# A change to a kernel

A Trainium2 kernel in raw Bass. Each change is traced through the code before it is run; then its result is given, and at the end why.

## The inputs

From the reference program:

~~~python
D_MODEL = 1024
BATCH = 1
SEQ = 128
DEPTH = 2
DEC_BATCH = 1
DEC_SEQ = 128
PAST_LEN = 128
F32 = jnp.float32
GRID_W = 64
HEAD_DIM = 64
HEADS_PER_GROUP = D_MODEL // (4 * HEAD_DIM)
MIX_WIDTH = 4 * HEADS_PER_GROUP * HEAD_DIM
WIN_HEADS = HEADS_PER_GROUP
WIN_KV_HEADS = WIN_HEADS // 2
WINDOW = 128
BLOCK = 128
DIFF_HEADS = HEADS_PER_GROUP
DIFF_HALF = HEAD_DIM // 2
MLA_HEADS = HEADS_PER_GROUP
MLA_Q_RANK = 3 * D_MODEL // 16
MLA_KV_RANK = D_MODEL // 8
MLA_NOPE = HEAD_DIM
MLA_ROPE = HEAD_DIM // 2
MLA_VDIM = HEAD_DIM
NA_HEADS = HEADS_PER_GROUP
NA_ROWS = 8
NA_COLS = 16
D_FF = ((8 * D_MODEL // 3 + 127) // 128) * 128
N_EXPERTS = 8
TOP_K = 2
D_FF_EXPERT = 7 * D_MODEL // 2
ROPE_THETA = 10000.0
EPS = 1e-6
NEG_INF = -1e30
DENSE_KEY_LIMIT = 2048
Q_BLOCK = 128
IN_WIDTH = sum(IN_SIZES)
kernel_name = 'hybrid_diffusion_parallel_heads_step'
~~~

The reference program's inputs, by name, type and shape:

~~~text
x_prompt: float32 [1, 128, 1024]
x_sample: float32 [1, 128, 1024]
cache_win_k: float32 [1, 2, 2, 128, 64]
cache_win_v: float32 [1, 2, 2, 128, 64]
cache_diff_k: float32 [1, 2, 4, 128, 64]
cache_diff_v: float32 [1, 2, 4, 128, 64]
cache_mla_ckv: float32 [1, 2, 128, 128]
cache_mla_kpe: float32 [1, 2, 128, 32]
cache_na_k: float32 [1, 2, 4, 128, 64]
cache_na_v: float32 [1, 2, 4, 128, 64]
c: float32 [1, 1024]
c_ctx: float32 [1024]
w_ada: float32 [2, 1024, 6144]
b_ada: float32 [2, 6144]
norm_mix_pre: float32 [2, 1024]
norm_mix_post: float32 [2, 1024]
norm_ffn_pre: float32 [2, 1024]
norm_ffn_post: float32 [2, 1024]
w_in: float32 [2, 1024, 2400]
w_o: float32 [2, 1024, 1024]
win_sink: float32 [2, 4]
diff_lq1: float32 [2, 32]
diff_lk1: float32 [2, 32]
diff_lq2: float32 [2, 32]
diff_lk2: float32 [2, 32]
diff_subln: float32 [2, 64]
mla_q_norm: float32 [2, 192]
mla_kv_norm: float32 [2, 128]
mla_wuq: float32 [2, 192, 384]
mla_wukv: float32 [2, 128, 512]
na_rpb: float32 [2, 4, 15, 31]
ffn_w_gate: float32 [1, 1024, 2816]
ffn_w_up: float32 [1, 1024, 2816]
ffn_w_down: float32 [1, 2816, 1024]
moe_router: float32 [1, 1024, 8]
moe_w_gate: float32 [1, 8, 1024, 3584]
moe_w_up: float32 [1, 8, 1024, 3584]
moe_w_down: float32 [1, 8, 3584, 1024]
~~~

## The kernel

This version passes the check below. Parts that the changes do not touch are left out, as marked.

~~~python
import math
from contextlib import ExitStack
import numpy as np
import concourse.bass as bass
from concourse import mybir
F32 = mybir.dt.float32
F32R = mybir.dt.float32r
I32 = mybir.dt.int32
ALU = mybir.AluOpType
ACT = mybir.ActivationFunctionType
AX = mybir.AxisListType.X
P = 128
D = 1024
KT = D // P
DEPTH = 2
EPS = 1e-6
GRID_W = 64
HD = 64
NA_COLS = 16
RPB_R, RPB_C = 15, 31
IN_W = 2400
FF = 2816
NE = 8
# ... lines 24 to 29 left out
NWIN = IN_W // WIN_N
NFF = FF // 256
NJ = FE // 512
CAP = P
# ... lines 34 to 40 stand in the diff
O_COL = {"A": 0, "B0": 256, "B1": 384, "C": 512, "D": 768}
K_WK, K_DK, K_NK, K_CKV, K_KPE, K_N = 0, 128, 384, 640, 768, 800
V_W, V_D, V_N, V_ALL = 0, 128, 384, 640
R_SINK, R_LAM, R_SUB, R_QN, R_KVN, R_N = 0, 4, 132, 196, 388, 516
ITEMS = ["A", "B0", "B1", "D", "C"]
FIRST = [["A", "B0", "B1", "D", "K", "C1"], ["A", "B0", "B1", "D", "Dc", "K", "BM", "C1"]]
LATER = ["C2", "C5", "C3", "C4"]
PREP = [FIRST[0] + LATER, FIRST[1] + LATER]
PREP_BANK = [{"A": 0, "B0": 2, "B1": 4, "D": 0, "K": 2, "C1": 4},
             {"A": 1, "B0": 3, "B1": 5, "D": 1, "Dc": 3, "K": 5, "BM": 1, "C1": 3}]
SCALE = {"A": HD ** -0.5, "B0": 32 ** -0.5, "B1": 32 ** -0.5, "D": HD ** -0.5, "C": 96 ** -0.5}
def constants():
    c = np.zeros((P, C_N), np.float32)
    i = np.arange(P)
    c[:, C_ID:C_ID + P] = np.eye(P)
    c[:, C_UP:C_UP + P] = i[:, None] < i[None, :]
    c[:, C_ONE:C_ONE + P] = 1.0
    c[:, C_IOTA:C_IOTA + P] = i[None, :]
# ... lines 59 to 61 left out
    start = np.clip(qc - NA_COLS // 2, 0, GRID_W - NA_COLS)
    c[:, C_MASK:C_MASK + P] = np.where((kc >= start) & (kc < start + NA_COLS), 0.0, -1e30)
    for width, cc, sc in ((64, C_COS64, C_SIN64), (32, C_COS32, C_SIN32)):
        h = width // 2
        inv = np.float32(10000.0) ** (-np.arange(0, h, 2, dtype=np.float32) / np.float32(h))
        for half, pos in ((0, i // GRID_W), (1, i % GRID_W)):
            ang = pos.astype(np.float32)[:, None] * inv[None, :]
            o = half * h
            c[:, cc + o:cc + o + h] = np.concatenate([np.cos(ang), np.cos(ang)], 1)
            c[:, sc + o:sc + o + h] = np.concatenate([-np.sin(ang), np.sin(ang)], 1)
    c[:, C_REV8:C_REV8 + 8] = 8 - np.arange(8)
# ... lines 73 to 78 stand in the diff
    ffn = [("ffn", 0, n) for n in range(3 * NFF)]
    def ada(l, *ns):
        return [("ada", l, n) for n in ns]
    for l in range(DEPTH):
# ... lines 83 to 136 left out
    return bass.AP(tensor=src.tensor, offset=l * n, ap=[[0, parts], [1, n]])
def program(nc, ins, outs):
# ... lines 139 to 142 left out
    with ExitStack() as ctx:
        def sb(name, shape, dt=F32):
            return ctx.enter_context(nc.sbuf_tensor(name, shape, dt))
        def sem(name):
            return ctx.enter_context(nc.semaphore(name))
        raw = sb("raw", [P, NRAW, UNIT])
        w_hi = sb("w_hi", [P, NSPL - 1, UNIT], F32R)
        w_lo = sb("w_lo", [P, NSPL - 1, UNIT], F32R)
        REGION = 11904
        region_at = nc.sbuf_base
        region = sb("region", [P, REGION])
        def region_r(name, o, shape):
            return nc.alloc_sbuf_tensor_at(name, shape, F32R, offset=region_at + 4 * o)
        y_hi, y_lo = region_r("y_hi", 5120, [P, D]), region_r("y_lo", 9216, [P, D])
        back = region_r("back", 8704, [P, 2, P])
        w_hi4, w_lo4 = region_r("w_hi4", 2048, [P, UNIT]), region_r("w_lo4", 5120, [P, UNIT])
        cst = sb("cst", [P, C_N])
        x = sb("x", [P, 2, D])
        xn = sb("xn", [P, 2, D])
        x_hi_at = nc.sbuf_base
        x_hi = sb("x_hi", [P, 2, D], F32R)
        probs_all = nc.alloc_sbuf_tensor_at("probs", [P, 2, 2, 4, 256], F32, offset=x_hi_at)
        x_lo = sb("x_lo", [P, 2, D], F32R)
        cond = sb("cond", [P, KT, 2, CG])
        mrow = sb("mrow", [P, 2, 512])
        mod = sb("mod", [P, DEPTH, 6, KT, 2])
        mtmp = sb("mtmp", [P, KT, 2])
        bcol = sb("bcol", [P, DEPTH, 6, KT])
        gcol = sb("gcol", [P, 4, DEPTH, KT])
        stat = sb("stat", [P, 144])
        par = sb("par", [P, R_N])
        small = sb("small", [P, 256])
        otmp = sb("otmp", [P, 256])
        sm = sb("sm", [P, 2, 32])
        lam = sb("lam", [P, 8])
        qz_at = nc.sbuf_base
        qz = sb("qz", [P, 6, 2, 4, P])
        w_hi3 = nc.alloc_sbuf_tensor_at("w_hi3", [P, UNIT], F32R, offset=qz_at)
        w_lo3 = nc.alloc_sbuf_tensor_at("w_lo3", [P, UNIT], F32R, offset=qz_at + 4 * UNIT)
        h_hi = sb("h_hi", [P, 512], F32R)
        h_lo = sb("h_lo", [P, 512], F32R)
# ... lines 184 to 189 stand in the diff
        o2 = o1 + 3072
        v_mla = [region[:, o2 + 256 * s:o2 + 256 + 512 * s] for s in range(2)]
        bm = region[:, o2 + 768:o2 + 1280]
        vcache = region[:, o2 + 1280:o2 + 1280 + V_ALL]
        o3 = o2 + 1280 + V_ALL
        kcache = region[:, o3:o3 + K_N]
        wuq = region[:, o3 + K_N:o3 + K_N + 768]
        wukv = region[:, o3 + K_N + 768:o3 + K_N + 1280]
# ... lines 198 to 200 left out
        hT = [region[:, D * s:D * (s + 1)] for s in range(2)]
        hrow = [region[:, 2048 + D * s:2048 + D * (s + 1)] for s in range(2)]
        sil = region[:, 4096:4608]
        hid = region[:, 4608:5120]
        acc = [region[:, 6144 + D * s:6144 + D * (s + 1)] for s in range(2)]
# ... lines 206 to 211 stand in the diff
        kp4 = [xn[:, 0, 384:512], xn[:, 1, 0:128], xn[:, 1, 128:256]]
        rows_c = region[0:16, 9000:9128]
        rows_s = region[0:16, 9128:9256]
        rows_g = region[0:64, 9256:9384]
        rows_b = region[0:96, 9384:9512]
        junk = region[:, 4096:5120]
        ps = ctx.enter_context(nc.psum_tensor("ps", [P, 8, 512], F32))
        def ident(n=P):
            return cst[0:n, C_ID:C_ID + n]
        def h_of(l, which):
            return hT if which else hTn
        raw_in = [sem(f"raw_in{i}") for i in range(NRAW)]
        hi_done, lo_done, hi_used, used = sem("hi_done"), sem("lo_done"), sem("unit_hi_used"), sem("unit_used")
        in_cst, in_c, in_g = sem("in_cst"), sem("in_c"), sem("in_g")
        in_x = [sem("in_x0"), sem("in_x1")]
        in_rtr = sem("in_rtr")
        in_layer = [sem("in_layer0"), sem("in_layer1")]
        cond_T, cond_ready = sem("cond_T"), sem("cond_ready")
        col_T = sem("col_T")
        qz_zero, cond_silu, init_T, init_cols = sem("qz_zero"), sem("cond_silu"), sem("init_T"), sem("init_cols")
        ada_used, row_evac, mod_ready = sem("ada_unit_used"), sem("row_evac"), sem("mod_ready")
        win_mm0, y_mm0 = sem("win_s0_done"), sem("y_s0_done")
        nsq, nrs, nxn, nT, nhi, nlo = (sem(n) for n in ("norm_sq", "norm_rstd", "norm_rows", "norm_T", "norm_hi", "norm_lo"))
        nh = [sem("norm_h_half0"), sem("norm_h_half1")]
        win_evac = [sem("win_evac0"), sem("win_evac1")]
        roped, kp4_ready = sem("roped"), [sem("kp4_ready0"), sem("kp4_ready1")]
        csq, crs = sem("c_sq"), sem("c_rstd")
        cnorm = sem("c_norm")
        m_done = sem("moe_done")
        qr_ready = sem("qr_ready")
        prep_mm = [sem("prep_mm0"), sem("prep_mm1")]
        prep_evac = [sem("prep_evac0"), sem("prep_evac1")]
        scores, sm_bias, probs_ready, diff_ready, pT, pt_evac, o_mm, o_evac = (sem(n) for n in ("scores", "softmax_bias", "probs_ready", "maps_subtracted", "probs_T", "probs_T_evac", "o_mm", "o_evac"))
        sink_d, sink_e = sem("sink_arg"), sem("sink_exp")
        lam_s, lam_e = sem("lam_sums"), sem("lam_exp")
        dsq, drs, o_ready, oT, o_hi, o_lo = (sem(n) for n in ("diff_sq", "diff_rstd", "o_ready", "o_T", "o_hi", "o_lo"))
        psq, prs, gb, gbs, x_upd = (sem(n) for n in ("post_sq", "post_rstd", "gate_bcast", "gate_bcast_sbuf", "x_updated"))
        f_sil, f_h, f_T, f_hi, f_lo = (sem(n) for n in ("ffn_silu", "ffn_h", "ffn_hT", "ffn_h_hi", "ffn_h_lo"))
        r_mm, r_rowT, r_row, r_diff, r_exp, r_pos, r_ready = (sem(n) for n in ("rt_logits", "rt_rows", "rt_rows_evac", "rt_diff", "rt_exp", "rt_pos", "rt_ready"))
# ... lines 251 to 256 stand in the diff
        NOUT = 8 * 16
        N_LAYER = (6 + 2 + 6 + 8 + 4) * 16
        def row_ps(m):
            return ps[:, row_bank(m), :]
# ... lines 261 to 266 left out
        def prep_copies(s, step, b):
# ... lines 268 to 281 left out
            if step == "D":
                return halves(QZ["D"], 0) + [pairs("D", ps[:, b, 256:512].rearrange("p (r k) -> p r k", r=2), 0)]
            if step == "Dc":
                return [pairs("D", ps[:, b, 0:256].rearrange("p (r k) -> p r k", r=2), P)]
# ... lines 286 to 333 left out
        def _(sp):
# ... lines 335 to 385 left out
            def moe_pass(p):
# ... lines 387 to 389 left out
                def expert(e, first):
                    for k, w in ((0, mwg), (2, mwu)):
                        for h in range(2):
                            if first:
                                slot_free(raw_of(b + k + h))
                            else:
                                free(7 * e, b + k + h)
                            moe_gu(raw_of(b + k + h) % NRAW, w, e, 0, h)
                    def block(j, first):
                        for k, w in ((0, mwg), (2, mwu)):
                            for h in range(2):
                                c = b + 4 + k + h
                                if first:
                                    slot_free(raw_of(c))
                                else:
                                    free(7 * e + (j - 1), c)
                                moe_gu(raw_of(c) % NRAW, w, e, j, h)
                        for h in range(2):
                            c = b + 8 + h
                            if first:
                                slot_free(raw_of(c))
                            else:
                                free(7 * e + (j - 1), c)
                            moe_d(raw_of(c) % NRAW, e, j - 1, h)
                    if first:
                        block(1, True)
                    with sp.Fori(2 if first else 1, NJ) as j:
                        block(j, False)
                    for h in range(2):
                        free(7 * e, b + 40 + h)
                        moe_d(raw_of(b + 40 + h) % NRAW, e, NJ - 1, h)
# ... lines 421 to 435 left out
        def _(pool):
            steps = [0]
            def link(i):
                steps[0] += 1
                i.then_inc(pool_step, 1)
                pool.wait_ge(pool_step, steps[0])
            pool.dma_start(rows_c[0:8, :], c_ctx.rearrange("(k n) -> k n", k=KT)).then_inc(in_c, 16)
            pool.dma_start(rows_c[8:16, :], c_lat[0].rearrange("(k n) -> k n", k=KT)).then_inc(in_c, 16)
            pool.dma_start(cst[:, :], consts).then_inc(in_cst, 16)
            pool.dma_start(x[:, 0, :], x_prompt[0]).then_inc(in_x[0], 16)
            pool.dma_start(x[:, 1, :], x_sample[0]).then_inc(in_x[1], 16)
            for i, v in enumerate((n_mix_pre, n_mix_post, n_ffn_pre, n_ffn_post)):
                pool.dma_start(rows_g[16 * i:16 * i + 16, :], v.rearrange("l (k n) -> (l k) n", k=KT)).then_inc(in_g, 16)
            pool.dma_start(rows_b, b_ada.rearrange("l (k n) -> (l k) n", n=P)).then_inc(in_g, 16)
            def rstd(dst, ssq, eps, done):
                n = ssq.shape[-1]
                link(pool.tensor_scalar(ssq, ssq, eps, None, ALU.add))
                pool.tensor_tensor(dst, ssq, cst[:, C_NEGH:C_NEGH + 1].to_broadcast([P, n]), ALU.pow).then_inc(done, 1)
# ... lines 454 to 469 left out
            def layer_loads(l):
# ... lines 471 to 493 left out
                for qr in range(2):
                    for kr in range(2):
                        first = (l * 4 * RPB_R + kr - qr + 7) * RPB_C - (GRID_W - 1) + NA_COLS - 1
# ... lines 497 to 507 left out
            for l in range(DEPTH):
# ... lines 509 to 515 left out
                for s in range(2):
# ... lines 517 to 519 left out
                    link(pool.tensor_scalar(stat[:, o + 2:o + 3], stat[:, o:o + 1], 1.0 / QR, EPS, ALU.mult, ALU.add))
                    link(pool.tensor_scalar(stat[:, o + 3:o + 4], stat[:, o + 1:o + 2], 1.0 / P, EPS, ALU.mult, ALU.add))
                    pool.tensor_tensor(stat[:, o + 4:o + 6], stat[:, o + 2:o + 4],
                                       cst[:, C_NEGH:C_NEGH + 1].to_broadcast([P, 2]), ALU.pow).then_inc(crs, 1)
# ... lines 524 to 535 left out
                    post_rstd(l, 0, s)
                    norm_rstd(l, 1, s)
                if l == 0:
                    layer_loads(1)
                    for s in range(2):
# ... lines 541 to 546 stand in the diff
        def _(act):
            split = [0]
            def hi(t, c):
                r = raw_of(c)
# ... lines 551 to 554 left out
                act.activation(split_hi(c, slice(0, width(c))), raw[:, r % NRAW, 0:width(c)], ACT.Copy).then_inc(hi_done, 1)
            def split_to(end):
                for u in range(split[0], end):
                    hi(0, u)
                split[0] = max(split[0], end)
            steps = [0]
            def link(i):
                steps[0] += 1
                i.then_inc(act_step, 1)
                act.wait_ge(act_step, steps[0])
            act.wait_ge(in_c, 32)
            act.activation(rows_s, rows_c, ACT.Silu).then_inc(cond_silu, 1)
            def rows(l, k):
# ... lines 568 to 571 left out
                act.activation(mrow[:, m % 2, :], row_ps(m), ACT.Copy).then_inc(row_evac, 1)
# ... lines 573 to 579 left out
            def norm_scale(l, which, s):
                q = 4 * l + 2 * which + s
                act.wait_ge(nrs, q + 1)
                for h in range(2):
                    act.activation(xn[:, s, 512 * h:512 * h + 512], x[:, s, 512 * h:512 * h + 512], ACT.Copy,
                                   scale=stat[:, 3 * q + 2:3 * q + 3]).then_inc(nxn, 1)
            def norm_h(l, which, s):
# ... lines 587 to 590 left out
                for k in range(4, KT):
                    src, scale = ps[:, T_bank(l, which, s) + 1, P * (k - 4):P * (k - 4) + P], mod[:, l, 3 * which + 1, k, s:s + 1]
                    if q < 2:
                        src, scale = h[:, P * k:P * k + P], 1.0
                    last = act.activation(h[:, P * k:P * k + P], src, ACT.Identity, bias=mod[:, l, 3 * which, k, s:s + 1], scale=scale)
                last.then_inc(nh[1], 1)
            def norm_hi(l, which, s):
                q = 4 * l + 2 * which + s
                for h in range(2):
                    act.wait_ge(nh[h], q + 1)
                    act.activation(x_hi[:, s, 512 * h:512 * h + 512], h_of(l, which)[s][:, 512 * h:512 * h + 512],
                                   ACT.Copy).then_inc(nhi, 1)
# ... lines 603 to 609 left out
            def exps(l, i):
# ... lines 611 to 614 left out
                for h in range(4):
                    src = probs(i)[:, h, 0:nk] if biased else score_view(s)[:, h, :]
                    last = act.activation(probs(i)[:, h, 0:nk], src, ACT.Exp, bias=sm[:, s, 4 + h:5 + h],
                                          scale=1.0 if biased else SCALE[it], accum_out=sm[:, s, 8 + h:9 + h])
# ... lines 619 to 644 left out
            def gate_rows(l, which, s, n, b):
                act.wait_ge(gb, 2 * (4 * l + 2 * which + s) + n + 1)
                act.activation(xn[:, s, 512 * n:512 * n + 512], ps[:, b, :], ACT.Copy).then_inc(gbs, 1)
            def ffn():
# ... lines 649 to 651 left out
                def h_round(f):
                    act.wait_ge(f_T, f + 1)
                    act.activation(h_hi[:, :], ps[:, 0, :], ACT.Copy).then_inc(f_hi, 1)
# ... lines 655 to 674 left out
            def route():
                for s in range(2):
                    act.wait_ge(r_rowT, s + 1)
                    act.activation(hrow[s].rearrange("p (a b) -> p a b", a=2), ps[:, 4 * s:4 * s + 2, :], ACT.Copy).then_inc(r_row, 1)
# ... lines 679 to 683 left out
                act.activation(rt[:, 11, 8:10], rt[:, 11, 6:8], ACT.Exp).then_inc(r_exp, 1)
                act.activation(rt[:, 9, 0:1], rt[:, 11, 6:7], ACT.Copy).then_inc(m_sil, 1)
            def gathered_hi(n):
                act.wait_ge(m_gath, n + 1)
                act.activation(x_hi[:, 0, :].rearrange("p (a b) -> p a b", a=2), ps[:, 4:6, :], ACT.Copy).then_inc(m_xhi, 1)
            def moe(p):
                b = MOE_U + 42 * NE * p
                def silu(gu_end):
                    act.wait_ge(used, gu_end)
                    act.activation(sil, ps[:, 6, :], ACT.Silu).then_inc(m_sil, 1)
# ... lines 694 to 705 stand in the diff
                            hi(7 * e, b + k)
                    if not first:
                        y_round(e - 1)
                    hi(7 * e, b + 3)
                    hi(7 * e, b + 4)
# ... lines 711 to 728 stand in the diff
                        h_round(n0 + j - 1)
                        silu(42 * e + 6 * j + b)
                        hi(7 * e + (j - 1), b + 9)
# ... lines 732 to 743 stand in the diff
                        norm_sq(0, 0, s)
                    for s in range(2):
                        norm_scale(0, 0, s)
                    rows(0, 1)
# ... lines 748 to 771 left out
                for j in range(NWIN):
# ... lines 773 to 776 left out
                    for dst, src in proj_copies(0, j):
                        last = act.activation(dst, src, ACT.Copy)
                    last.then_inc(win_evac[0], 1)
                    if j == NWIN - 2:
                        c_sq(0)
                        act.activation(kp4[0].rearrange("p (h d) -> p h d", h=4),
                                       proj[0][:, KPE:KPE + 32].unsqueeze(1).to_broadcast([P, 4, 32]), ACT.Copy).then_inc(kp4_ready[0], 1)
# ... lines 784 to 801 left out
                for s in range(2):
                    act.wait_ge(oT, 2 * l + s + 1)
                    act.activation(x_hi[:, s, :].rearrange("p (a b) -> p a b", a=2), o_T(s), ACT.Copy).then_inc(o_hi, 1)
# ... lines 805 to 843 left out
        def _(dve):
            steps, split = [0], [0]
            def link(i):
                steps[0] += 1
                i.then_inc(dve_step, 1)
                dve.wait_ge(dve_step, steps[0])
# ... lines 850 to 872 left out
            def section(l, k):
# ... lines 874 to 881 left out
                if k % 3 == 0:
                    dve.tensor_tensor(two(mod[:, l, k, :, :]), src, col(bcol[:, l, k, :]), ALU.add).then_inc(mod_ready, 1)
                else:
                    link(dve.tensor_tensor(two(mtmp[:, :, :]), src, col(bcol[:, l, k, :]), ALU.add))
                    g = gcol[:, {1: 0, 2: 1, 4: 2, 5: 3}[k], l, :]
                    dve.scalar_tensor_tensor(out=mod[:, l, k, :, :], in0=mtmp[:, :, :], scalar=1.0 if k % 3 == 1 else 0.0,
                                             in1=b2(g, 2), op0=ALU.add, op1=ALU.mult).then_inc(mod_ready, 1)
# ... lines 889 to 918 left out
            def prep(l, k):
# ... lines 920 to 923 left out
                if step == "BM":
                    mask = cst[:, C_MASK:C_MASK + P].unsqueeze(1).to_broadcast([P, 4, P])
                    dve.tensor_tensor(bm.rearrange("p (h k) -> p h k", h=4), ps[:, b, :].rearrange("p (h k) -> p h k", h=4),
                                      mask, ALU.add).then_inc(prep_evac[1], 1)
# ... lines 928 to 946 left out
            def soft_pre(l, i):
# ... lines 948 to 952 left out
                if it == "D" and s == 1:
# ... lines 954 to 959 left out
                    dve.tensor_scalar(nb, mx, -1.0, None, ALU.mult).then_inc(sm_bias, 1)
                    return
                link(dve.tensor_reduce(mx, v, AX, ALU.max))
                if it != "A":
                    dve.tensor_scalar(nb, mx, -sc, None, ALU.mult).then_inc(sm_bias, 1)
# ... lines 965 to 967 left out
                dve.tensor_scalar(nb, sm[:, s, 24:28], -1.0, None, ALU.mult).then_inc(sm_bias, 1)
# ... lines 969 to 995 left out
            def soft_out(l, i):
# ... lines 997 to 999 left out
                if it not in ("B0", "B1"):
                    xo = xn[:, s, O_COL[it]:O_COL[it] + 256]
                    if it == "A":
                        dve.tensor_tensor(xo.rearrange("p (h d) -> p h d", h=4), out_view(s).rearrange("p (h d) -> p h d", h=4),
                                          b2(sm[:, s, 20:24], HD), ALU.mult).then_inc(o_evac, 1)
                    else:
                        dve.tensor_tensor(xo.rearrange("p (b a d) -> p a b d", b=2, a=2), out_view(s).rearrange("p (a b d) -> p a b d", a=2, b=2),
                                          sm[:, s, 20:24].rearrange("p (a b) -> p a b", a=2).unsqueeze(3).to_broadcast([P, 2, 2, HD]),
                                          ALU.mult).then_inc(o_evac, 1)
# ... lines 1009 to 1011 left out
                dve.tensor_tensor(ob, o, b2(sm[:, s, 20:24:2], HD), ALU.mult).then_inc(o_evac, 1)
                dve.wait_ge(o_evac, n)
                if it == "B1":
# ... lines 1015 to 1017 left out
                    dve.tensor_reduce(stat[:, st:st + 4], otmp[:, :].rearrange("p (h d) -> p h d", h=4), AX,
                                      ALU.add).then_inc(dsq, 1)
# ... lines 1020 to 1029 left out
            def residual(l, which, s):
                q = 4 * l + 2 * which + s
                dve.wait_ge(prs, q + 1)
                dve.scalar_tensor_tensor(out=x[:, s, :], in0=xn[:, s, :], scalar=stat[:, 26 + 3 * q:27 + 3 * q], in1=x[:, s, :],
                                         op0=ALU.mult, op1=ALU.add).then_inc(x_upd, 1)
# ... lines 1035 to 1060 left out
            def route():
                R = [rt[:, i, :].rearrange("p (s e) -> p s e", s=2) for i in range(8)]
                col = [rt[:, 11, 2 * i:2 * i + 2] for i in range(8)]
                logit, eq, sel1, sel2, rest, mask, wt, tmp = R
                m1, t, m2, dm, ex, g1, g2, mx = col
                rev = cst[:, C_REV8:C_REV8 + 8].unsqueeze(1).to_broadcast([P, 2, NE])
                def first_max(sel, v, m):
                    link(dve.tensor_reduce(m, v, AX, ALU.max))
                    link(dve.tensor_tensor(eq, v, b2(m, NE), ALU.is_equal))
                    link(dve.tensor_tensor(eq, eq, rev, ALU.mult))
                    link(dve.tensor_reduce(t, eq, AX, ALU.max))
                    link(dve.tensor_tensor(sel, eq, b2(t, NE), ALU.is_equal))
# ... lines 1073 to 1075 left out
                link(dve.scalar_tensor_tensor(out=rest, in0=sel1, scalar=-3.0e38, in1=logit, op0=ALU.mult, op1=ALU.add))
# ... lines 1077 to 1079 left out
                for s in range(2):
                    last = dve.memset(acc[s], 0.0)
                last.then_inc(m_h, 1)
                dve.wait_ge(r_exp, 1)
                link(dve.tensor_scalar(tmp[:, 0, 0:2], ex, 1.0, None, ALU.add))
                link(dve.reciprocal(g1, tmp[:, 0, 0:2]))
                link(dve.tensor_mul(g2, ex, g1))
                link(dve.tensor_tensor(wt, sel1, b2(g1, NE), ALU.mult))
                link(dve.tensor_tensor(tmp, sel2, b2(g2, NE), ALU.mult))
                link(dve.memset(comb[:, :, :], 0.0))
                link(dve.memset(pos[:, :, :, :], -1.0 - 2 * P))
                link(dve.tensor_add(comb[:, :, 0:NE], wt, tmp))
                dve.wait_ge(r_pos, 1)
                for s in range(2):
                    link(dve.scalar_tensor_tensor(out=tmp[:, s, :], in0=ps[:, 3, 8 * s:8 * s + 8], scalar=1.0,
                                                  in1=mask[:, s, :], op0=ALU.add, op1=ALU.mult))
                for p in range(2):
# ... lines 1097 to 1109 stand in the diff
                               x_hi[:, 0, :].rearrange("p (a b) -> p a b", a=2)).then_inc(m_xlo, 1)
            def moe(p):
                b = MOE_U + 42 * NE * p
                def hidden(n, up_end):
                    dve.wait_ge(m_sil, n + 2)
                    dve.wait_ge(used, up_end)
                    dve.tensor_mul(hid, ps[:, 7, :], sil).then_inc(m_h, 1)
                def h_rest(n):
                    dve.wait_ge(m_hi, n + 1)
# ... lines 1119 to 1153 stand in the diff
                        h_rest(n0 + j - 1)
                        lo(7 * e + (j - 1), b + 9)
                        hidden(n0 + j, 42 * e + 6 * j + (b + 2))
# ... lines 1157 to 1168 stand in the diff
                lam_init = 0.8 - 0.6 * math.exp(-0.3 * l)
                if l == 0:
                    init_columns()
                    section(0, 1)
                    h = [h_of(0, 0)[s].rearrange("p (k t) -> p k t", k=KT) for s in range(2)]
                    for s in range(2):
                        dve.wait_ge(nT, 2 * s + 2)
                        last = dve.tensor_tensor(h[s], ps[:, 2 * s:2 * s + 2, :].rearrange("p a (b t) -> p (a b) t", t=P),
                                                 b2(mod[:, 0, 1, :, s], P), ALU.mult)
                    link(last)
                    section(0, 0)
                    for s in range(2):
                        dve.tensor_tensor(h[s][:, 0:4, :], h[s][:, 0:4, :], b2(mod[:, 0, 0, 0:4, s], P), ALU.add).then_inc(nh[0], 1)
# ... lines 1182 to 1194 left out
                for j in range(NWIN):
# ... lines 1196 to 1203 left out
                    if j == 2:
# ... lines 1205 to 1207 left out
                        dve.tensor_copy(kp4[2].rearrange("p (h d) -> p h d", h=4),
                                        kcache[:, K_KPE:K_KPE + 32].unsqueeze(1).to_broadcast([P, 4, 32])).then_inc(kp4_ready[1], 1)
                    if j == 3:
                        dve.wait_ge(win_evac[1], NWIN * l + 4)
                        link(rope(proj[1][:, KPE:KPE + 32], 1, 32))
                        dve.tensor_copy(kp4[1].rearrange("p (h d) -> p h d", h=4),
                                        proj[1][:, KPE:KPE + 32].unsqueeze(1).to_broadcast([P, 4, 32])).then_inc(roped, 1)
# ... lines 1215 to 1223 left out
                for i in range(2):
                    o = R_LAM + 64 * i
                    last = dve.tensor_tensor_reduce(out=xn[:, 1, 512 + 32 * i:544 + 32 * i], in0=par[:, o:o + 32], in1=par[:, o + 32:o + 64],
                                                    scale=1.0, scalar=0.0, op0=ALU.mult, op1=ALU.add, accum_out=lam[:, i:i + 1])
# ... lines 1228 to 1236 left out
                for i in range(10):
# ... lines 1238 to 1247 left out
                    if i in (6, 7):
# ... lines 1249 to 1254 left out
                        dve.tensor_tensor(o4, o4, par[:, R_SUB:R_SUB + 64].unsqueeze(1).to_broadcast([P, 4, HD]),
                                          ALU.mult).then_inc(o_ready, 1)
# ... lines 1257 to 1288 left out
            dve.memset(rt[:, 10, :], 0.0).then_inc(m_done, 1)
# ... lines 1290 to 1294 left out
        def _(pe):
# ... lines 1296 to 1326 left out
            pe.transpose(ps[:, 6, 0:16], rows_s, ident(16)).then_inc(cond_T, 1)
# ... lines 1328 to 1349 left out
            def cols(k, n):
                return slice(n * k, n * k + n)
# ... lines 1352 to 1618 left out
            def route():
                pe.wait_ge(in_rtr, 16)
                for s in range(2):
# ... lines 1622 to 1628 left out
                    for k in range(KT):
                        last = pe.matmul(ps[:, 2, cols(s, NE)], hT[s][:, cols(k, P)], rtr[:, k, :], start=k == 0, stop=k == KT - 1)
                    if s:
                        last.then_inc(r_mm, 1)
                    for k in range(KT):
                        last = pe.transpose(ps[:, 4 * s + k // 4, cols(k % 4, P)], hT[s][:, cols(k, P)], ident())
# ... lines 1635 to 1639 left out
                up, one = cst[:, C_UP:C_UP + P], cst[:, C_ONE:C_ONE + P]
                mask = [rt[:, 5, cols(s, NE)] for s in range(2)]
                for n, pair in enumerate(((up, None), (one, up), (one, one))):
                    for s, m in enumerate(pair):
                        if m is not None:
                            last = pe.matmul(ps[:, 3, cols(n, NE)], m, mask[s], start=s == 0, stop=s == 1 or pair[1] is None)
                last.then_inc(r_pos, 1)
# ... lines 1647 to 1658 stand in the diff
                                            for k in range(4)])
                def hidden_T(n):
                    pe.wait_ge(m_h, n + 2)
                    for r in range(4):
                        last = pe.transpose(ps[:, 0, cols(r, P)], hid[:, cols(r, P)], ident())
                    last.then_inc(m_T, 1)
                def down(t, c, n, first=False, final=False):
                    pe.wait_ge(m_hi, n + 1)
                    pe.wait_ge(m_lo, n + 1)
                    for h in range(2):
                        products(t, c + h, [(ps[:, 2 + q, :], h_hi[:, cols(2 * h + r, P)], h_lo[:, cols(2 * h + r, P)],
                                             slice(1024 * r + 512 * q, 1024 * r + 512 * q + 512),
                                             first and h == 0 and r == 0, final and h == 1 and r == 1)
# ... lines 1672 to 1707 stand in the diff
                        gate_up(7 * e + (j - 1), b + 4, 0)
                        hidden_T(n0 + j - 1)
# ... lines 1710 to 1726 stand in the diff
                    pe.wait_ge(cond_ready, 1)
                    for n in (4, 5, 6, 7):
                        ada(0, n)
                    pe.wait_ge(in_g, 80)
                    pe.transpose(ps[:, 4, 0:64], rows_g, ident(64))
                    pe.transpose(ps[:, 4, 128:224], rows_b, ident(96)).then_inc(init_T, 1)
# ... lines 1733 to 1744 left out
                for j in range(NWIN):
                    for s in range(2):
                        if j >= 2:
                            pe.wait_ge(win_evac[s], NWIN * l + j - 1)
                        for h in range(2):
                            if j == 0:
                                norm_ready(l, 0, s, h)
                            last = products_of(s, win_u(l, j) + h,
                                               [(ps[:, 2 + 2 * (j % 2) + s, 0:WIN_N], *xcols(s, 4 * h + k), cols(k, WIN_N),
# ... lines 1754 to 1790 left out
~~~

## The check

Each version is built for the chip and then run in the instruction-level simulator with its race detector on. The run must end, and the outputs must be finite and agree with the reference within bounds. A version can fail by a data race, a semaphore race, a deadlock, NaN or inf, wrong values, a read of memory that it has not written, or a refusal by the build. The simulator fills memory that was never written with NaN and refuses most reads of bytes that still belong to an earlier tile.

## Change 1, to the kernel above

~~~diff
--- before.py
+++ after.py
@@ -34,7 +34,8 @@
 QA, KA, VA, QB, KB, VB, CQ, CKV, KPE, QD, KD, VD = 0, 256, 384, 512, 768, 1024, 1280, 1472, 1600, 1632, 1888, 2144
 C_ID, C_UP, C_ONE, C_IOTA, C_ANTI, C_MASK = 0, 128, 256, 384, 512, 640
 C_COS64, C_SIN64, C_COS32, C_SIN32, C_REV8, C_NEGH, C_SEL = 768, 832, 896, 928, 960, 968, 970
-C_N = C_SEL + 4
+C_TOK, C_DUM = C_SEL + 4, C_SEL + 6
+C_N = C_SEL + 7
 CG = 32
 KEYS = {"A": 0, "B0": 1, "B1": 2, "D": 3, "C": 5, "rope": 7}
 QZ = {"A": 0, "B0": 1, "B1": 2, "D": 3, "C": 4, "rope": 5}
@@ -73,6 +74,7 @@
     for i in range(4):
         c[i::CG, C_SEL + i] = 1.0
     c[:, C_NEGH] = -0.5
+    c[:, C_TOK], c[:, C_TOK + 1], c[:, C_DUM] = i + 1, i + P + 1, i + 2 * P + 1
     return c
 def stream():
     units = []
@@ -184,6 +186,9 @@
         pos = sb("pos", [P, 2, 2, NE + 1])
         comb = sb("comb", [P, 2, NE + 1])
         flag = sb("flag", [P, 1], I32)
+        from_row, to_row = sb("from_row", [P, NE], I32), sb("to_row", [P, NE], I32)
+        h_dram = nc.dram_tensor("h_rows", (2 * P, D), F32, kind="Internal").ap()
+        y_dram = nc.dram_tensor("y_rows", (3 * P, D), F32, kind="Internal").ap()
         proj = [region[:, s * IN_W:(s + 1) * IN_W] for s in range(2)]
         o1 = 2 * IN_W
         keys = [region[:, o1 + 1024 * s:o1 + 1024 + 2048 * s] for s in range(2)]
@@ -206,6 +211,10 @@
         pick = region[:, 8192:8448].rearrange("p (s c) -> p s c", s=2)
         pickw = region[:, 8448:8704].rearrange("p (s c) -> p s c", s=2)
         gate = region[:, 10240:10241]
+        slot_in = region[:, 10248:10280].rearrange("p (s e c) -> p s e c", s=2, c=2)
+        gates_e = region[:, 10280:10288]
+        pick_all = region[:, 0:2048].rearrange("p (e s c) -> p e s c", e=NE, s=2)
+        y_row, g_row = region[:, 5120:6144], region[:, 9216:10240]
         hTn = [region[:, o1 + D * s:o1 + D * (s + 1)] for s in range(2)]
         rt = region[:, 8960:9152].rearrange("p (a b) -> p a b", a=12)
         rtr = region[:, 9152:9216].rearrange("p (k e) -> p k e", k=KT)
@@ -251,6 +260,7 @@
         m_pick, m_gath, m_xhi, m_xlo, m_pw, m_bT, m_back = (sem(n) for n in ("moe_pick", "moe_gather", "moe_x_hi", "moe_x_lo", "moe_pick_w", "moe_back_T", "moe_back"))
         m_sil, m_h, m_T, m_hi, m_lo = (sem(n) for n in ("moe_silu", "moe_h", "moe_hT", "moe_h_hi", "moe_h_lo"))
         m_y0, m_y1, m_c, m_acc = (sem(n) for n in ("moe_y_half0", "moe_y_half1", "moe_comb", "moe_acc"))
+        m_idx, m_hrow, m_zero, m_grow, m_add, m_sum = (sem(n) for n in ("moe_idx", "moe_h_stored", "moe_y_zeroed", "moe_rows_gathered", "moe_rows_added", "moe_sum_loaded"))
         out_ctx = [sem("out_ctx0"), sem("out_ctx1")]
         out_x = sem("out_x")
         pool_step, act_step, dve_step = sem("pool_step"), sem("act_step"), sem("dve_step")
@@ -541,6 +551,34 @@
                         post_rstd(0, 1, s)
                     for s in range(2):
                         norm_rstd(1, 0, s)
+            def rows_of_experts():
+                pool.wait_ge(m_h, 1)
+                for i in range(3):
+                    pool.dma_start(y_dram[P * i:P * i + P, :], acc[i % 2]).then_inc(m_zero, 16)
+                for s in range(2):
+                    pool.wait_ge(r_row, s + 1)
+                    pool.dma_start(h_dram[P * s:P * s + P, :], hrow[s]).then_inc(m_hrow, 16)
+                pool.wait_ge(m_idx, 1)
+                pool.wait_ge(m_hrow, 32)
+                pool.wait_ge(m_zero, 48)
+                for e in range(NE):
+                    if e:
+                        pool.wait_ge(m_gath, e)
+                        pool.indirect_dma_start(g_row, None, h_dram, bass.IndirectOffsetOnAxis(ap=from_row[:, e:e + 1], axis=0)).then_inc(m_grow, 16)
+                    if e > 1:
+                        if e > 2:
+                            pool.wait_ge(m_add, 16 * (e - 2))
+                        pool.wait_ge(m_y0, e - 1)
+                        pool.indirect_dma_start(y_dram, bass.IndirectOffsetOnAxis(ap=to_row[:, e - 2:e - 1], axis=0), y_row, None,
+                                                compute_op=ALU.add).then_inc(m_add, 16)
+                pool.wait_ge(m_add, 16 * (NE - 2))
+                pool.wait_ge(m_y0, NE - 1)
+                pool.indirect_dma_start(y_dram, bass.IndirectOffsetOnAxis(ap=to_row[:, NE - 2:NE - 1], axis=0), y_row, None,
+                                        compute_op=ALU.add).then_inc(m_add, 16)
+                pool.wait_ge(m_add, 16 * (NE - 1))
+                for s in range(2):
+                    pool.dma_start(acc[s], y_dram[P * s:P * s + P, :]).then_inc(m_sum, 16)
+            rows_of_experts()
             for s in range(2):
                 post_rstd(1, 1, s)
         @block.scalar
@@ -694,12 +732,27 @@
                 def h_round(n):
                     act.wait_ge(m_T, n + 1)
                     act.activation(h_hi[:, :], ps[:, 0, :], ACT.Copy).then_inc(m_hi, 1)
-                def y_round(e):
+                def y_round(e, last=False):
                     act.wait_ge(used, 42 * e + (b + 42))
-                    act.wait_ge(m_back, e + (8 * p + 1))
-                    act.activation(y_hi[:, :].rearrange("p (a b) -> p a b", a=2), ps[:, 2:4, :], ACT.Copy,
-                                   scale=gate).then_inc(m_y0, 1)
-                def expert(e, first):
+                    if p or last:
+                        act.wait_ge(m_back, e + 2 if p else 1)
+                        if not p:
+                            act.wait_ge(m_add, 16 * (NE - 1))
+                        act.activation(y_hi[:, :].rearrange("p (a b) -> p a b", a=2), ps[:, 2:4, :], ACT.Copy,
+                                       scale=gate if p else gates_e[:, e:e + 1]).then_inc(m_y0, 1)
+                        return
+                    act.wait_ge(m_idx, 1)
+                    act.activation(gate, gates_e[:, bass.ds(e, 1)], ACT.Copy)
+                    act.wait_ge(m_hrow, 32)
+                    act.wait_ge(m_add, 16 * e)
+                    act.activation(y_row.rearrange("p (a b) -> p a b", a=2), ps[:, 2:4, :], ACT.Copy, scale=gate).then_inc(m_y0, 1)
+                def back_copy(e):
+                    act.wait_ge(m_bT, e + (p + 1))
+                    if p:
+                        act.wait_ge(m_c, 2 * e + 2)
+                        act.activation(gate, ps[:, 1, 256:257], ACT.Copy)
+                    act.activation(back[:, :, :], ps[:, 1, 0:256].rearrange("p (s c) -> p s c", s=2), ACT.Copy).then_inc(m_back, 1)
+                def expert(e, first, last=False):
                     n0 = 7 * e + 56 * p
                     for k in range(3):
                         if not first or p:
@@ -711,18 +764,15 @@
                     silu(42 * e + (b + 2))
                     hi(7 * e, b + 5)
                     hi(7 * e, b + 6)
-                    act.wait_ge(m_bT, e + (8 * p + 1))
-                    if not first:
-                        act.wait_ge(m_c, 2 * e + 16 * p)
-                    elif p:
-                        act.wait_ge(m_c, 16 * p)
-                    act.activation(gate, ps[:, 1, 256:257], ACT.Copy)
-                    act.activation(back[:, :, :], ps[:, 1, 0:256].rearrange("p (s c) -> p s c", s=2), ACT.Copy).then_inc(m_back, 1)
+                    if p:
+                        back_copy(e)
                     hi(7 * e, b + 7)
                     hi(7 * e, b + 8)
                     h_round(n0)
                     silu(42 * e + (b + 6))
                     hi(7 * e, b + 9)
+                    if first and not p:
+                        back_copy(e)
                     with act.Fori(2, NJ) as j:
                         for k in range(5):
                             hi(7 * e + (j - 1), b + 4 + k)
@@ -732,12 +782,15 @@
                     hi(7 * e, b + 40)
                     hi(7 * e, b + 41)
                     h_round(n0 + (NJ - 1))
-                    gathered_hi(e + (9 * p + 1))
-                gathered_hi(9 * p)
+                    if not last:
+                        gathered_hi(e + (8 * p + 1))
+                gathered_hi(8 * p)
                 expert(0, True)
-                with act.Fori(1, NE) as e:
+                with act.Fori(1, NE if p else NE - 1) as e:
                     expert(e, False)
-                y_round(NE - 1)
+                if not p:
+                    expert(NE - 1, False, last=True)
+                y_round(NE - 1, last=True)
             for l in range(DEPTH):
                 if l == 0:
                     for s in range(2):
@@ -1097,13 +1150,26 @@
                     link(dve.tensor_scalar(pos[:, p, :, 0:NE], tmp, 1.0 + CAP * p, None, ALU.subtract))
                 link(dve.tensor_reduce(mx[:, 0:1], ps[:, 3, 16:24], AX, ALU.max))
                 dve.tensor_copy(flag[:, :], mx[:, 0:1]).then_inc(r_ready, 1)
-            def picks(p, e):
+            def picks(e):
                 iota = cst[:, C_IOTA:C_IOTA + P]
                 for s in range(2):
-                    dve.tensor_scalar(pick[:, s, :], iota, pos[:, p, s, bass.ds(e, 1)], None, ALU.is_equal)
-                    last = dve.tensor_scalar(pickw[:, s, :], iota, pos[:, p, s, bass.ds(e, 1)], comb[:, s, bass.ds(e, 1)],
+                    dve.tensor_scalar(pick[:, s, :], iota, pos[:, 1, s, bass.ds(e, 1)], None, ALU.is_equal)
+                    last = dve.tensor_scalar(pickw[:, s, :], iota, pos[:, 1, s, bass.ds(e, 1)], comb[:, s, bass.ds(e, 1)],
                                              ALU.is_equal, ALU.mult)
                 last.then_inc(m_pick, 1)
+            def picks_of(first, end):
+                for e in range(first, end):
+                    for s in range(2):
+                        last = dve.tensor_scalar(pick_all[:, e, s, :], cst[:, C_IOTA:C_IOTA + P], pos[:, 0, s, e:e + 1], None, ALU.is_equal)
+                return last
+            def slot_tables():
+                val = ps[:, 1, 256:256 + 2 * NE].rearrange("p (e c) -> p e c", c=2)
+                t = rt[:, 7, 0:NE]
+                dve.wait_ge(m_bT, 1)
+                dve.tensor_copy(gates_e, val[:, :, 0])
+                dve.tensor_scalar(from_row[:, :], val[:, :, 1], 1.0, 0.0, ALU.subtract, ALU.max)
+                link(dve.tensor_scalar(t, val[:, :, 1], 0.0, cst[:, C_DUM:C_DUM + 1], ALU.is_equal, ALU.mult))
+                dve.scalar_tensor_tensor(out=to_row[:, :], in0=val[:, :, 1], scalar=-1.0, in1=t, op0=ALU.add, op1=ALU.add).then_inc(m_idx, 1)
             def gathered_lo(n):
                 dve.wait_ge(m_xhi, n + 1)
                 dve.tensor_sub(x_lo[:, 0, :].rearrange("p (a b) -> p a b", a=2), ps[:, 4:6, :],
@@ -1119,35 +1185,45 @@
                     dve.tensor_sub(h_lo[:, :], ps[:, 0, :], h_hi[:, :]).then_inc(m_lo, 1)
                 def y_rest(e):
                     dve.wait_ge(m_y0, e + (8 * p + 1))
-                    dve.scalar_tensor_tensor(out=y_lo[:, :].rearrange("p (a b) -> p a b", a=2), in0=ps[:, 2:4, :], scalar=gate,
+                    dve.scalar_tensor_tensor(out=y_lo[:, :].rearrange("p (a b) -> p a b", a=2), in0=ps[:, 2:4, :],
+                                             scalar=gate if p else gates_e[:, e:e + 1],
                                              in1=y_hi[:, :].rearrange("p (a b) -> p a b", a=2), op0=ALU.mult,
                                              op1=ALU.subtract).then_inc(m_y1, 1)
                 def accumulate(e):
                     for s in range(2):
-                        dve.wait_ge(m_c, 2 * e + (16 * p + s + 1))
+                        dve.wait_ge(m_c, 2 * e + s + 3 if p else s + 1)
+                        if not p:
+                            dve.wait_ge(m_sum, 32)
                         a = acc[s].rearrange("p (a b) -> p a b", a=2)
                         dve.tensor_add(a, a, ps[:, 4 - 2 * s:6 - 2 * s, :]).then_inc(m_acc, 1)
-                def expert(e, first):
+                def expert(e, first, last=False):
                     n0 = 7 * e + 56 * p
                     for k in range(3):
                         if not first or p:
                             lo(7 * e, b + k)
-                    if not first:
+                    if not first and p:
                         y_rest(e - 1)
                     for k in range(3, 6):
                         lo(7 * e, b + k)
                     hidden(n0, 42 * e + (b + 4))
+                    if first and not p:
+                        dve.tensor_copy(slot_in[:, :, :, 0], comb[:, :, 0:NE])
+                        dve.tensor_copy(slot_in[:, :, :, 1], cst[:, C_TOK:C_TOK + 2].unsqueeze(2).to_broadcast([P, 2, NE]))
+                        picks_of(1, NE).then_inc(m_pick, 1)
                     lo(7 * e, b + 6)
-                    if not first:
-                        accumulate(e - 1)
-                    dve.wait_ge(m_bT, e + (8 * p + 1))
-                    dve.wait_ge(m_gath, e + (9 * p + 1))
-                    picks(p, e + 1)
+                    if p:
+                        if not first:
+                            accumulate(e - 1)
+                        dve.wait_ge(m_bT, e + 2)
+                        dve.wait_ge(m_gath, e + 9)
+                        picks(e + 1)
                     lo(7 * e, b + 7)
                     lo(7 * e, b + 8)
                     h_rest(n0)
                     lo(7 * e, b + 9)
                     hidden(n0 + 1, 42 * e + (b + 8))
+                    if first and not p:
+                        slot_tables()
                     with dve.Fori(2, NJ) as j:
                         for k in range(5):
                             lo(7 * e + (j - 1), b + 4 + k)
@@ -1157,12 +1233,18 @@
                     lo(7 * e, b + 40)
                     lo(7 * e, b + 41)
                     h_rest(n0 + (NJ - 1))
-                    gathered_lo(e + (9 * p + 1))
-                picks(p, 0)
-                gathered_lo(9 * p)
+                    if not last:
+                        gathered_lo(e + (8 * p + 1))
+                if p:
+                    picks(0)
+                else:
+                    picks_of(0, 1).then_inc(m_pick, 1)
+                gathered_lo(8 * p)
                 expert(0, True)
-                with dve.Fori(1, NE) as e:
+                with dve.Fori(1, NE if p else NE - 1) as e:
                     expert(e, False)
+                if not p:
+                    expert(NE - 1, False, last=True)
                 y_rest(NE - 1)
                 accumulate(NE - 1)
             for l in range(DEPTH):
@@ -1647,12 +1729,31 @@
             def moe(p):
                 b = MOE_U + 42 * NE * p
                 def gather(n):
-                    pe.wait_ge(m_pick, n + (9 * p + 1))
+                    pe.wait_ge(m_pick, n + 3 if p else 1)
                     for k in range(KT):
                         for s in range(2):
-                            last = pe.matmul(ps[:, 4 + k // 4, cols(k % 4, P)], hrow[s][:, cols(k, P)], pick[:, s, :],
+                            last = pe.matmul(ps[:, 4 + k // 4, cols(k % 4, P)], hrow[s][:, cols(k, P)], pick[:, s, :] if p else pick_all[:, 0, s, :],
                                              start=s == 0, stop=s == 1)
                     last.then_inc(m_gath, 1)
+                def gathered_T(n):
+                    pe.wait_ge(m_grow, 16 * n)
+                    for k in range(KT):
+                        last = pe.transpose(ps[:, 4 + k // 4, cols(k % 4, P)], g_row[:, cols(k, P)], ident())
+                    last.then_inc(m_gath, 1)
+                def slots():
+                    pe.wait_ge(m_pick, 2)
+                    for t in range(2):
+                        pe.transpose(ps[:, 1, cols(t, P)], pick_all[:, NE - 1, t, :], ident())
+                    for e in range(NE):
+                        for s in range(2):
+                            last = pe.matmul(ps[:, 1, 256 + 2 * e:258 + 2 * e], pick_all[:, e, s, :], slot_in[:, s, e, :], start=s == 0, stop=s == 1)
+                    last.then_inc(m_bT, 1)
+                def slot_T():
+                    for t in range(2):
+                        pe.transpose(ps[:, 1, cols(t, P)], pick[:, t, :], ident())
+                    for t in range(2):
+                        last = pe.matmul(ps[:, 1, 256:257], pickw[:, t, :], cst[:, C_ONE:C_ONE + 1], start=t == 0, stop=t == 1)
+                    last.then_inc(m_bT, 1)
                 def gate_up(t, c, up):
                     for h in range(2):
                         products(t, c + h, [(ps[:, 6 + up, :], *xcols(0, 4 * h + k), cols(k, 512), h == 0 and k == 0, h == 1 and k == 3)
@@ -1672,36 +1773,35 @@
                                             for r in range(2) for q in range(2)])
                 def combine(e):
                     pe.wait_ge(m_y0, e + (8 * p + 1))
-                    pe.wait_ge(m_y1, e + (8 * p + 1))
-                    pe.wait_ge(m_back, e + (8 * p + 1))
+                    pe.wait_ge(m_y1, e + 2 if p else 1)
+                    pe.wait_ge(m_back, e + 2 if p else 1)
                     for s in range(2):
                         for h in range(2):
                             pe.matmul(ps[:, 4 - 2 * s + h, :], back[:, s, :], y_hi[:, cols(h, 512)], start=True, stop=False)
                             last = pe.matmul(ps[:, 4 - 2 * s + h, :], back[:, s, :], y_lo[:, cols(h, 512)], start=False, stop=True)
                         last.then_inc(m_c, 1)
-                def expert(e, first):
+                def expert(e, first, last=False):
                     n0 = 7 * e + 56 * p
-                    pe.wait_ge(m_xhi, e + (9 * p + 1))
-                    pe.wait_ge(m_xlo, e + (9 * p + 1))
+                    pe.wait_ge(m_xhi, e + (8 * p + 1))
+                    pe.wait_ge(m_xlo, e + (8 * p + 1))
                     pe.wait_ge(m_sil, n0 + 1)
                     gate_up(7 * e, b, 0)
                     pe.wait_ge(m_h, n0 + 1)
                     gate_up(7 * e, b + 2, 1)
-                    if not first:
-                        combine(e - 1)
-                    for t in range(2):
-                        pe.transpose(ps[:, 1, cols(t, P)], pick[:, t, :], ident())
-                    for t in range(2):
-                        last = pe.matmul(ps[:, 1, 256:257], pickw[:, t, :], cst[:, C_ONE:C_ONE + 1], start=t == 0, stop=t == 1)
-                    last.then_inc(m_bT, 1)
+                    if p:
+                        if not first:
+                            combine(e - 1)
+                        slot_T()
                     pe.wait_ge(m_sil, n0 + 2)
                     gate_up(7 * e, b + 4, 0)
                     hidden_T(n0)
                     gate_up(7 * e + 1, b, 1)
-                    if not first:
-                        pe.wait_ge(m_acc, 2 * e + 16 * p)
-                    elif p:
-                        pe.wait_ge(m_acc, 16 * p)
+                    if p:
+                        pe.wait_ge(m_acc, 2 * e + 2)
+                    elif first:
+                        slots()
+                    else:
+                        pe.wait_ge(m_y0, e)
                     down(7 * e + 1, b + 2, n0, first=True)
                     with pe.Fori(2, NJ) as j:
                         pe.wait_ge(m_sil, n0 + j + 1)
@@ -1710,17 +1810,22 @@
                         gate_up(7 * e + j, b, 1)
                         down(7 * e + j, b + 2, n0 + j - 1)
                     hidden_T(n0 + (NJ - 1))
-                    gather(e + 1)
+                    if p:
+                        gather(e + 1)
+                    elif not last:
+                        gathered_T(e + 1)
                     down(7 * e, b + 40, n0 + (NJ - 1), final=True)
                 if p == 0:
                     pe.wait_ge(r_row, 2)
                     pe.wait_ge(gbs, 16)
                 else:
-                    pe.wait_ge(m_acc, 16)
+                    pe.wait_ge(m_acc, 2)
                 gather(0)
                 expert(0, True)
-                with pe.Fori(1, NE) as e:
+                with pe.Fori(1, NE if p else NE - 1) as e:
                     expert(e, False)
+                if not p:
+                    expert(NE - 1, False, last=True)
                 combine(NE - 1)
             for l in range(DEPTH):
                 if l == 0:
~~~

### Trace

1. Hunks, in order.
   - Constants: `C_TOK`, `C_DUM` columns; `C_N` grows by 3.
   - Buffers: `from_row`, `to_row` (I32, [P, 8]) and DRAM `h_rows` (256 rows), `y_rows` (384 rows).
   - Region views: `slot_in` 10248:10280, `gates_e` 10280:10288, `pick_all` 0:2048, `y_row` 5120:6144 (bytes of `y_hi`), `g_row` 9216:10240 (bytes of `y_lo`).
   - Semaphores: `m_idx, m_hrow, m_zero, m_grow, m_add, m_sum`.
   - Pool: `rows_of_experts`, with gathers, accumulating scatters and two loads into `acc`.
   - ACT: `y_round` gets a p = 0 path through `gate` and `y_row`; `back_copy` reads bank 1; the last p = 0 expert is peeled.
   - DVE: `picks(e)`, `picks_of`, `slot_tables`; a new scalar in `y_rest` and new counts in `accumulate`.
   - PE: `gathered_T` (banks 4, 5), `slots` and `slot_T` (bank 1); new waits in `combine` and `expert`.

2. Does `pick_all` at 0:2048 overwrite `hT` while it is still read? DVE writes it after `dve.wait_ge(r_pos, 1)` in `route()`. PE increments `r_pos` after its transposes and logit matmuls of `hT`, and the Trainium skill's TensorE page says matmuls complete in program order. `hrow` starts at 2048, beyond the new view.

3. Do the table values and indices fit? With `val` = token + 1, an occupied slot gives `from_row` = val - 1. An empty one gives max(-1, 0) = 0. For `to_row`, an empty slot has t = i + 257, so -1 + i + 257 = i + 256, which lies in 256..383 and is unique per partition. Occupied slots give 0..255, distinct within one expert. `y_rows` has 384 rows and all are zeroed from `acc` after `pool.wait_ge(m_h, 1)`. An empty slot's gate sum is 0 over finite rows. The indices hold.

4. Can Pool, PE and ACT deadlock in p = 0?
   - `gather(0)` makes `m_gath` 1. Pool e = 1 passes and issues gather 1; `gathered_T(1)` waits for `m_grow` 16 and makes `m_gath` 2.
   - Pool e = 2 issues gather 2, then waits `m_y0` 1, met by `y_round(0)` inside expert 1, and issues add 0.
   - Middle trip, e = 4: `m_gath` 4 comes at the end of expert 2, gather 4 follows, then `m_add` 32 and `m_y0` 3, met by `y_round(2)` in expert 3. That `y_round(2)` needs `m_add` 32, from adds 0 and 1, already issued.
   - Last trip, e = 7: gather 7 after `m_gath` 7, add 5 after `m_y0` 6. Then add 6 after `m_y0` 7, met in the peeled expert 7. `m_add` ends at 112 = 16·(NE - 1), which is what the last `y_round` waits for.
   
   No cycle. One gather and one add are in flight at a time on their own semaphores, so intermediate counts cannot be met by another DMA.

5. Are the aliases of `y_hi` and `y_lo` ordered? ACT writes `y_hi` only after `m_add` 112, when every scatter has read `y_row`. DVE writes `y_lo` after `m_y0` 8, which follows `used` for expert 7's final `down`. That follows the last `gathered_T` on PE, so `g_row` is no longer read. Closed.

6. Do the p = 1 counts line up? p = 0 leaves `m_c` 2, `m_acc` 2, `m_bT` 1, `m_back` 1, `m_y1` 1, `m_y0` 8, `m_gath` 8, `m_pick` 2. p = 1 asks at e = 0 for `m_bT` 2, `m_back` 2, `m_y0` 9, `m_y1` 2, `m_c` 3 and 4, `m_pick` 3. At e = 7 `m_c` is 17 and 18, equal to 2 + 16. These agree.

7. Is `gate` ordered between its write and its use in the p = 0 `y_round`? The lines are:
   `act.activation(gate, gates_e[:, bass.ds(e, 1)], ACT.Copy)`
   `act.wait_ge(m_hrow, 32)`
   `act.wait_ge(m_add, 16 * e)`
   `act.activation(y_row..., ps[:, 2:4, :], ACT.Copy, scale=gate).then_inc(m_y0, 1)`
   The first has no `then_inc` and no `link`. The next engine instruction on ACT reads `gate` as its per-partition scale, a read after write on one queue. The waits between could only order it if their increments followed the write. `m_hrow` is raised by Pool's stores of `hrow`; Pool raises `m_idx` no more than ACT does, and needs `m_hrow` 32 itself before any gather. At e = 0 the second wait is for 0. At e = 3 it is for 48, raised by adds 0 to 2. Add 2 depends on `y_round(2)`, an earlier trip, not on this trip's write. At e = 6 it is 96, from adds up to 5, likewise earlier.

8. Could the queue itself close step 7? ACT issues in order, but the Trainium skill's VectorE page says a same-engine read after write is not safe without a semaphore. It names a ScalarE accumulator output used as the next operation's scale being read stale. A plain activation output as scale is the same kind of pointer operand. The kernel's own ACT `link` helper exists for such pairs. The removed code had this ordered: `gate` was written before `back`, whose `then_inc(m_back, 1)` was awaited by `y_round`. The p = 0 path dropped that wait, while the p = 1 path keeps `m_back`. So the pair stands unordered, on every schedule, at the first trip e = 0.

9. A detail for step 7: `m_idx` is raised by DVE's last operation in `slot_tables`, not by Pool. It orders `gates_e` before ACT's read of it, and says nothing about `gate`.

10. Bank 1 after `slots()`: ACT's `back_copy` reads `ps[:, 1, 0:256]` after `m_bT` 1. DVE's `slot_tables` reads `ps[:, 1, 256:272]` after the same `m_bT` 1. ACT has already passed `silu(b + 6)` and `hi(b + 9)`, and DVE has already passed `hidden(n0 + 1, ...)`. Nothing orders the two. The Trainium skill's PSUM page counts a ScalarE read beside a VectorE read of one bank and quadrant as a collision. This is a second unordered access, in expert 0, earlier in time; whether a checker flags read against read is not shown.

11. Remaining places. `slots()` waits for `m_pick` 2, raised after DVE's `slot_in` and `pick_all` writes. Its groups run one after another in the bank, so `start` clearing harms none. The moving operands are fp32 with 2 columns. `m_sum` reaches 32 only with both loads done. The unprinted lines are taken not to touch steps 7 or 10.

12. Weighing: counts, indices and aliases hold. The `gate` write is read as a scale by the next ACT instruction with nothing between them that depends on it, certain on every schedule. The bank 1 pair adds a second hazard of the same class. The forecast is a data race report, with the bank 1 reads first if they are checked, else `gate` in `y_round(0)`.

Verdict before the run: it fails with a data race (chance of passing: 6 in 100).

### Result

The version failed with a data race.

~~~text
PsumBankConflict: PSUM bank conflict (core 0): Activation READ(ps) and the earlier DVE READ(ps) both use PSUM bank 1, partitions 0-31, and nothing orders them: the earlier instruction is DVE instruction #545 and engine Activation is only synchronized with DVE instructions through #538.
Prior Instruction I-3575 : DVE TensorScalarPtr out=[dt.float32@region_set+9072:[[11904, 128], [1, 8]]] in=[dt.float32@ps_set+769:[[4096, 128], [2, 8]], 0, dt.float32@cst_set+976:[[977, 128], [1, 1]]] op0=AluOpType.is_equal reverse0=False op1=AluOpType.mult reverse1=False apply_transpose=False is_tensor_scalar_addr=False is_scalar_tensor_tensor=False is_tensor_tensor_scan=False negate_second_output=False  update:S[dve_step]++1
Current Instruction I-1748 : ACT Activation wait:S[moe_back_T]>=1 out=[dt.float32r@back_51_set:[[256, 128], [1, 256]]] in=[dt.float32@ps_set+512:[[4096, 128], [1, 256]], 0, 1, 0] func=ActivationFunctionType.Copy  update:S[moe_back]++1
~~~

## Trying a fix

Step 10 found this fault: I-1748 is `back_copy` in ACT, and I-3575 (DVE #545, update `dve_step`) is the linked `is_equal` in `slot_tables`, beyond the #538 that ACT knows. ACT must wait for `m_idx`. Step 7's unordered `gate` pair needs its own semaphore.

~~~diff
--- before.py
+++ after.py
@@ -262,4 +262,5 @@
         m_y0, m_y1, m_c, m_acc = (sem(n) for n in ("moe_y_half0", "moe_y_half1", "moe_comb", "moe_acc"))
         m_idx, m_hrow, m_zero, m_grow, m_add, m_sum = (sem(n) for n in ("moe_idx", "moe_h_stored", "moe_y_zeroed", "moe_rows_gathered", "moe_rows_added", "moe_sum_loaded"))
+        m_gate = sem("moe_gate")
         out_ctx = [sem("out_ctx0"), sem("out_ctx1")]
         out_x = sem("out_x")
@@ -743,5 +744,6 @@
                         return
                     act.wait_ge(m_idx, 1)
-                    act.activation(gate, gates_e[:, bass.ds(e, 1)], ACT.Copy)
+                    act.activation(gate, gates_e[:, bass.ds(e, 1)], ACT.Copy).then_inc(m_gate, 1)
+                    act.wait_ge(m_gate, e + 1)
                     act.wait_ge(m_hrow, 32)
                     act.wait_ge(m_add, 16 * e)
@@ -752,4 +754,6 @@
                         act.wait_ge(m_c, 2 * e + 2)
                         act.activation(gate, ps[:, 1, 256:257], ACT.Copy)
+                    else:
+                        act.wait_ge(m_idx, 1)
                     act.activation(back[:, :, :], ps[:, 1, 0:256].rearrange("p (s c) -> p s c", s=2), ACT.Copy).then_inc(m_back, 1)
                 def expert(e, first, last=False):
~~~

`m_idx` comes from the last read of bank 1 in `slot_tables`, which needs only ACT work issued before `back_copy`, so the wait orders the reads without a cycle. The new semaphore rises once per `y_round(0)` to `y_round(6)`, matching e + 1 inside the loop and in the peeled expert. It costs one more semaphore. The indirect transfers and the accumulating scatter have not yet run in the check, and a fault hidden there is the main risk. Chance of passing: 73 in 100.

The patched version stopped with an error in the simulator.

~~~text
ValueError: indirect scatter repeats destination indices within one instruction (index: positions) {3: [0, 1, 2, 3, 4, 5, 6, 7, 8, 9, 10, 11, 12, 13, 14, 15, 16, 17, 18, 19, 20, 21, 22, 23, 24, 25, 26, 27, 28, 29, 30, 31, 32, 33, 34, 35, 36, 37, 38, 39, 40, 41, 42, 43, 44, 45, 46, 47, 48, 49, 50, 51, 52, 53, 54, 55, 56, 57, 58, 59, 60, 61], 131: [62, 63, 64, 65, 66, 67, 68, 69, 70, 71, 72, 73], 259: [74, 75, 76, 77, 78, 79, 80, 81, 82, 83, 84, 85, 86, 87, 88, 89, 90, 91, 92, 93, 94, 95, 96, 97, 98, 99, 100, 101, 102, 103, 104, 105, 106, 107, 108, 109, 110, 111, 112, 113, 114, 115, 116, 117, 118, 119, 120, 121, 122, 123, 124, 125, 126, 127]} with compute_op=add: trn2 combines the initial value with ONE of those positions' data, not all of them; destination indices must be unique within an indirect DMA
~~~

### A second try, on top of the first

The bank 1 report is gone, and the run has reached the accumulating scatter, so the first fault is cured and another that it hid now shows. The message lists index 3 for positions 0 to 61, 131 for 62 to 73 and 259 for 74 to 127. In `constants()` the loop `for i in range(4):` rebinds `i`, the partition vector, to the integer 3 before the change's line that fills `C_TOK` and `C_DUM`. Those columns are therefore 4, 132 and 260 on every partition. `slot_tables` subtracts 1 for occupied slots, giving 3 and 131, and adds 260 to -1 for empty ones, giving 259. Step 3 assumed one value per partition. The gather indices in `from_row` are wrong by the same slip. A repair must supply a vector at that line; no other printed line of `constants()` uses `i` after the loop.

~~~diff
--- before.py
+++ after.py
@@ -75,5 +75,6 @@
         c[i::CG, C_SEL + i] = 1.0
     c[:, C_NEGH] = -0.5
-    c[:, C_TOK], c[:, C_TOK + 1], c[:, C_DUM] = i + 1, i + P + 1, i + 2 * P + 1
+    tok = np.arange(P)
+    c[:, C_TOK], c[:, C_TOK + 1], c[:, C_DUM] = tok + 1, tok + P + 1, tok + 2 * P + 1
     return c
 def stream():
~~~

Occupied slots now carry their own token, 0 to 255, and empty slots partition + 256, so one scatter names each of its 128 rows once and stays within the 384 rows. The sums in `slots` select one integer of at most 256, which fp32 holds exactly. Left as risk are the later scatters, the second conflict in order that this error could hide, and the comparison of values, none of which has been reached. Chance of passing: 80 in 100.

The patched version passed the check.

The last run confirms the constants as a fault of their own: with that line mended the check passes; the patched version was not run on a chip. The patch cures both reported faults and keeps the change. It gives up the overlap of `back_copy` with `slot_tables`. The wait on `m_gate` was never tested alone: "needs its own semaphore" is shown neither by a report nor by a run without it.

## Why change 1 failed

By the Trainium skill's PSUM page the unit of conflict is bank and 32-partition quadrant, reads against reads included, so different columns do not help. Two waits on the same producer's increment leave the waiting engines unordered. Before the change ACT read both `gate` and `back` from bank 1, and the printed DVE lines had no read beside them.

The second fault is one of values. A Python `for` statement rebinds its name in the enclosing function, and an array column set from a scalar is filled without complaint. The trace took `i` for the partition vector. Before the change no printed line used `i` after that loop, so the rebinding was harmless. The skill's DMA page gives the rule that makes it fatal here: destination indices must be unique within one indirect DMA, because of repeated accumulating writes only one addend lands.

On a chip (not run) the same overlap would, by that page, raise `PSUM_COLLISION` and mostly give the colliding readers wrong data. It is a harm whenever the two reads overlap in time.

The trace in hindsight. Step 10 decided the first result: it named the pair and the shared `m_bT` 1, and left open whether read against read is checked. It is.

Step 3 is false where it calls the empty slots' indices unique per partition and says that the indices hold, and step 12 repeats it. Its sentence that occupied slots give 0..255, distinct within one expert, is false too: they gave only 3 and 131. Its algebra is sound, but it took `C_TOK` and `C_DUM` as written without following `i` through `constants()`.

The recount agrees elsewhere: `m_gath` 8, `m_add` 112, and `m_c` 17 and 18 at the last trip.

Steps 7 and 8, the `gate` write and scale read, are neither confirmed nor refuted: the first run stopped before that pair, and both tries carried the added wait. The VectorE page makes the hazard likely. What step 11 says of the unprinted lines cannot be checked against the printed code.

To carry over. When a change adds a second engine reading a PSUM bank, check that the two readers do not merely wait on the same producer: ScalarE and VectorE reads of one bank and quadrant need an order between them, even on disjoint columns. When it adds a table of indices, follow each name in its formula back to its last assignment before trusting the algebra.
